# A change to a kernel

A Trainium2 kernel in Tile. Each change is traced through the code before it is run; then its result is given, and at the end why.

## The inputs

From the reference program:

~~~python
D_MODEL = 1024
BATCH = 1
SEQ = 512
DEPTH = 1
N_META = 16
HGRN_DK = 128
HGRN_HEADS = D_MODEL // HGRN_DK
HGRN_DV = D_MODEL // HGRN_HEADS
HGRN_WIDTH = HGRN_HEADS * HGRN_DK
CHUNK = 64
POOL_WINDOWS = (2, 4, 8, 16)
POOL_GROUPS = len(POOL_WINDOWS)
POOL_GROUP_DIM = 128
POOL_WIDTH = POOL_GROUPS * POOL_GROUP_DIM
D_FF = -(-8 * D_MODEL // (3 * 256)) * 256
EPS = 1e-6
SPLIT_SIZES = (HGRN_WIDTH, HGRN_WIDTH, HGRN_HEADS * HGRN_DV, HGRN_HEADS * HGRN_DV,
               POOL_WIDTH, D_MODEL, D_MODEL)
SPLIT_POINTS = tuple(int(v) for v in np.cumsum(SPLIT_SIZES)[:-1])
IN_WIDTH = int(sum(SPLIT_SIZES))
kernel_name = "hgrn2_pool_gated_hybrid"
_drawn_inputs = setup_inputs
def setup_inputs(seed: int = 0) -> dict:
    key = jax.random.key(seed)
    ks = jax.random.split(key, 17)
    f32 = jnp.float32
    def w(k, shape, fan_in):
        return jax.random.normal(k, shape, f32) * (fan_in ** -0.5)
    def gain(k, shape):
        return 1.0 + 0.02 * jax.random.normal(k, shape, f32)
    return {
        "x": jax.random.normal(ks[0], (BATCH, SEQ, D_MODEL), f32),
        "meta_tokens": jax.random.normal(ks[1], (N_META, D_MODEL), f32),
        "norm_mix_g": gain(ks[2], (DEPTH, D_MODEL)),
        "w_in": w(ks[3], (DEPTH, D_MODEL, IN_WIDTH), D_MODEL),
        "lb_raw": 0.5 * jax.random.normal(ks[4], (DEPTH + 1, HGRN_WIDTH), f32),
        "hgrn_norm_g": gain(ks[5], (DEPTH, HGRN_DV)),
        "pool_w": w(ks[6], (DEPTH, POOL_GROUPS, POOL_GROUP_DIM, POOL_GROUP_DIM), POOL_GROUP_DIM),
        "pool_scale": gain(ks[7], (DEPTH, POOL_WIDTH)),
        "w_branch_a": w(ks[8], (DEPTH, HGRN_HEADS * HGRN_DV, D_MODEL), HGRN_HEADS * HGRN_DV),
        "w_branch_b": w(ks[9], (DEPTH, POOL_WIDTH, D_MODEL), POOL_WIDTH),
        "w_out": w(ks[10], (DEPTH, D_MODEL, D_MODEL), D_MODEL),
        "norm_ffn_g": gain(ks[11], (DEPTH, D_MODEL)),
        "w_ffn_gate": w(ks[12], (DEPTH, D_MODEL, D_FF), D_MODEL),
        "w_ffn_up": w(ks[13], (DEPTH, D_MODEL, D_FF), D_MODEL),
        "w_ffn_down": w(ks[14], (DEPTH, D_FF, D_MODEL), D_FF),
        "norm_final_g": gain(ks[15], (D_MODEL,)),
    }
def setup_inputs(seed=0):
    import zlib
    import numpy as np
    out = dict(_drawn_inputs(seed))
    spreads = {}
    factors = {'meta_tokens': 2.872,
     'norm_mix_g': 4.128,
     'lb_raw': 3.059,
     'hgrn_norm_g': 23.577,
     'pool_scale': 22.086,
     'norm_ffn_g': 15.952,
     'norm_final_g': 8.171}
    for name, (base, spread) in spreads.items():
        noise = np.random.default_rng([zlib.crc32(name.encode()), seed]).standard_normal(out[name].shape)
        drawn = base * np.exp(spread * noise) if base else spread * noise
        out[name] = __import__('jax').numpy.asarray(drawn.astype(out[name].dtype))
    for name, factor in factors.items():
        out[name] = (out[name] * factor).astype(out[name].dtype)
    return out
~~~

## The kernel

This version passes the check below.

~~~python
from contextlib import ExitStack
import concourse.bass as bass
import concourse.tile as tile
from concourse import mybir
from concourse.masks import make_identity
from concourse._compat import with_exitstack
F32 = mybir.dt.float32
F32R = mybir.dt.float32r
I32 = mybir.dt.int32
AF = mybir.ActivationFunctionType
ALU = mybir.AluOpType
AX = mybir.AxisListType
P = 128
D = 1024
T = 512
NM = 16
TT = T + NM
TR = 576
KT = D // P
NH = 8
NG = 4
NC = T // P
POOL = 512
DFF = 2816
NF = DFF // P
EPS = 1e-6
O_Q, O_F, O_I, O_OG, O_P, O_GA, O_GB = 0, 1024, 2048, 3072, 4096, 4608, 5632
def f32(ap):
    return ap.bitcast(F32)
@with_exitstack
def hybrid_layer(ctx: ExitStack, tc: tile.TileContext, x, meta_tokens, norm_mix_g, w_in, lb_raw,
                 hgrn_norm_g, pool_w, pool_scale, w_branch_a, w_branch_b, w_out, norm_ffn_g,
                 w_ffn_gate, w_ffn_up, w_ffn_down, norm_final_g, out):
    nc = tc.nc
    cst = ctx.enter_context(tc.tile_pool(name="cst", bufs=1))
    wp = ctx.enter_context(tc.tile_pool(name="wp", bufs=3))
    big = ctx.enter_context(tc.tile_pool(name="big", bufs=1))
    g4 = ctx.enter_context(tc.tile_pool(name="g4", bufs=22))
    sm = ctx.enter_context(tc.tile_pool(name="sm", bufs=2))
    psm = ctx.enter_context(tc.tile_pool(name="psm", bufs=5, space=bass.MemoryType.PSUM))
    psh = ctx.enter_context(tc.tile_pool(name="psh", bufs=3, space=bass.MemoryType.PSUM))
    w_in = w_in[0]
    w_branch_a, w_branch_b, w_out = w_branch_a[0], w_branch_b[0], w_out[0]
    w_ffn_gate, w_ffn_up, w_ffn_down = w_ffn_gate[0], w_ffn_up[0], w_ffn_down[0]
    def g4t(name, dt=F32, shape=(P, 1024)):
        return g4.tile(list(shape), dt, tag="g4", name=name)
    def t5(name, cols=T):
        return sm.tile([P, TT], F32, tag="t5", name=name, bufs=8)[:, 0:cols]
    def bank(pool, name):
        return pool.tile([P, 512], F32, tag=pool.name, name=name)
    xt = []
    for c in range(NC):
        t = g4t(f"x{c}")
        xt.append(t)
    xm = g4t("xm")
    gmb = g4t("gmb")
    prow = cst.tile([32, P], F32, name="prow")
    pw = cst.tile([P, 4, P], F32, name="pw")
    def load_x(c):
        nc.sync.dma_start(xt[c], x[0, c * P:(c + 1) * P, :])
    ident = cst.tile([P, P], F32, name="ident")
    make_identity(nc, ident)
    mhalf = cst.tile([P, 4], F32, name="mhalf")
    nc.gpsimd.memset(mhalf, -0.5)
    mask = cst.tile([P, 5, 16], F32, name="mask")
    ones = cst.tile([P, 32], F32, name="ones")
    nc.vector.memset(ones, 1.0)
    maski = mask.bitcast(I32)
    def make_masks():
        for m, (h, step, hi) in enumerate(((1, 2, 0), (1, 2, 1), (2, 4, 1), (4, 8, 3), (8, 16, 7))):
            wide = sm.tile([P, 4, 16], F32, tag="mw", name=f"mw{m}", bufs=1)
            nc.gpsimd.memset(wide, 1.0)
            v = wide.rearrange("p c (b h) -> p c b h", h=h)
            for op_lo in (True, False):
                nc.gpsimd.affine_select(out=v, in_=v, compare_op=ALU.is_ge, fill=0.0, base=0 if op_lo else hi,
                                        pattern=[[-32, 4], [-step, 16 // h], [0, h]] if op_lo else
                                        [[32, 4], [step, 16 // h], [0, h]],
                                        channel_multiplier=1 if op_lo else -1)
            nc.vector.reduce_sum(mask[:, m, :], wide.rearrange("p c b -> p b c"), axis=AX.X)
    class Weights:
        def __init__(self):
            self.src, self.raw, self.parts, self.used = [], [], [], 0
        def add(self, src, kt, cols):
            self.src.append((src, kt, cols))
        def load(self, n):
            while len(self.raw) < min(n, len(self.src)):
                i = len(self.raw)
                src, kt, cols = self.src[i]
                raw = wp.tile([P, kt, cols], F32, tag="wr", name=f"wr{i}")
                nc.sync.dma_start(raw, src.rearrange("(k p) c -> p k c", p=P))
                self.raw.append(raw)
        def split(self, n):
            n = min(n, len(self.src))
            self.load(n)
            while len(self.parts) < n:
                self.high()
                self.low()
        def high(self):
            i = len(self.parts)
            _, kt, cols = self.src[i]
            h = wp.tile([P, kt, cols], F32R, tag="wh", name=f"wh{i}")
            nc.scalar.copy(out=h, in_=self.raw[i])
            self.parts.append([h])
        def low(self, eng=nc.vector):
            i = len(self.parts) - 1
            _, kt, cols = self.src[i]
            l = wp.tile([P, kt, cols], F32R, tag="wl", name=f"wl{i}")
            eng.tensor_sub(l, self.raw[i], f32(self.parts[i][0]))
            self.parts[i].append(l)
        def get(self, ahead=1):
            i = self.used
            self.used += 1
            self.split(i + 1 + ahead)
            self.load(i + 3 + ahead)
            return self.parts[i]
    W = Weights()
    def add_rows(w, rows, c0, cols, kn):
        for r in range(0, rows, kn * P):
            W.add(w[r:r + kn * P, c0:c0 + cols], kn, cols)
    def mm3(ps, sh, sl, mh, ml, first=True, last=True):
        nc.tensor.matmul(ps, sh, mh, start=first, stop=False)
        nc.tensor.matmul(ps, sh, ml, start=False, stop=False)
        nc.tensor.matmul(ps, sl, mh, start=False, stop=last)
    def rstd_of(ss, n, dim, name, rows=P):
        r = sm.tile([P, 4], F32, tag="rstd", name=name, bufs=6)
        nc.gpsimd.tensor_scalar(out=r[:rows, :n], in0=ss[:rows], scalar1=1.0 / dim, scalar2=EPS,
                                op0=ALU.mult, op1=ALU.add)
        nc.gpsimd.tensor_tensor(out=r[:rows, :n], in0=r[:rows, :n], in1=mhalf[:rows, :n], op=ALU.pow)
        return r
    def add_branch_b(j):
        add_rows(w_in, D, O_GB + j * 256, 256, 4)
        add_rows(w_branch_b, POOL, j * 256, 256, 4)
    def add_group(g):
        for o in (O_F, O_I, O_Q):
            add_rows(w_in, D, o + g * 256, 256, 4)
    add_group(0)
    for j in range(2):
        add_rows(w_in, D, O_P + j * 256, 256, 4)
    add_group(1)
    add_branch_b(0)
    add_branch_b(1)
    add_group(2)
    add_branch_b(2)
    add_group(3)
    add_branch_b(3)
    for j in range(4):
        add_rows(w_in, D, O_OG + j * 256, 256, 4)
    for j in range(4):
        add_rows(w_in, D, O_GA + j * 256, 256, 4)
        add_rows(w_branch_a, D, j * 256, 256, 4)
    for half in range(2):
        add_rows(w_out, D, half * 512, 512, 2)
    for j in range(NF // 2):
        add_rows(w_ffn_gate, D, j * 256, 256, 4)
        add_rows(w_ffn_up, D, j * 256, 256, 4)
    for half in range(2):
        add_rows(w_ffn_down, DFF, half * 512, 512, 2)
    nTh = big.tile([P, KT, TR], F32R, tag="bigA", name="nTh")
    nTl = big.tile([P, KT, TR], F32R, tag="bigB", name="nTl")
    def squares(src, rows, name):
        sq = g4t(f"sq_{name}")
        ss = sm.tile([P, 1], F32, tag="ss", name=f"ss_{name}", bufs=4)
        nc.scalar.activation(sq[:rows], src[:rows], AF.Square, accum_out=ss[:rows])
        return rstd_of(ss, 1, D, f"r_{name}", rows)
    def scale_rows(src, r, rows, gb, name):
        n = g4t(f"n_{name}")
        for q in range(2):
            qs = slice(q * 512, (q + 1) * 512)
            nc.vector.scalar_tensor_tensor(out=n[:rows, qs], in0=src[:rows, qs], scalar=r[:rows, 0:1],
                                           in1=gb[:rows, qs], op0=ALU.mult, op1=ALU.mult)
        return n
    def norm_rows(src, rows, gb, name):
        return scale_rows(src, squares(src, rows, name), rows, gb, name)
    def transposes(n, rows, name, q, pool=psh):
        ps = bank(pool, f"tp_{name}{q}")
        for j in range(4):
            k = 4 * q + j
            nc.tensor.transpose(ps[:, j * P:j * P + rows], n[:rows, k * P:(k + 1) * P],
                                ident[:rows, :rows])
        return ps.rearrange("p (k t) -> p k t", t=P)[:, :, :rows]
    def high_part(v, rows, th, col, q):
        nc.scalar.copy(out=th[:, 4 * q:4 * q + 4, col:col + rows], in_=v)
    def low_part(v, rows, th, tl, col, q):
        nc.vector.tensor_sub(tl[:, 4 * q:4 * q + 4, col:col + rows], v,
                             f32(th[:, 4 * q:4 * q + 4, col:col + rows]))
    def to_feature_major(n, rows, th, tl, col, name):
        for q in range(2):
            v = transposes(n, rows, name, q)
            high_part(v, rows, th, col, q)
            low_part(v, rows, th, tl, col, q)
    load_x(0)
    nc.sync.dma_start(gmb, norm_mix_g[0].partition_broadcast(P))
    load_x(1)
    W.load(1)
    nc.sync.dma_start(prow[0:16], lb_raw.rearrange("l (h p) -> (l h) p", p=P))
    nc.sync.dma_start(prow[16:20], pool_scale.rearrange("l (h p) -> (l h) p", p=P))
    nc.sync.dma_start(prow[20:21], hgrn_norm_g)
    nc.sync.dma_start(prow[21:29], norm_mix_g.rearrange("l (h p) -> (l h) p", p=P))
    load_x(2)
    W.load(2)
    nc.sync.dma_start(xm[:NM], meta_tokens)
    load_x(3)
    W.load(3)
    nc.sync.dma_start(pw, pool_w[0].rearrange("g c d -> c g d"))
    par = cst.tile([P, 93], F32, name="par")
    lmx = cst.tile([P, 8], F32, name="lmx")
    le = cst.tile([P, 16], F32, name="le")
    lb = cst.tile([P, 8], F32, name="lb")
    oml = cst.tile([P, 8], F32, name="oml")
    pscale = par[:, 16:20]
    hgain = par[:, 20:21]
    def load_parameters():
        pps = bank(psm, "pps")
        nc.tensor.transpose(pps[:, 0:29], prow[0:29, :], ident[0:29, 0:29])
        nc.vector.tensor_copy(par[:, 0:29], pps[:, 0:29])
    def parameters():
        nc.vector.tensor_tensor(lmx, par[:, 0:8], par[:, 8:16], ALU.max)
        nc.vector.tensor_sub(le[:, 0:8], par[:, 0:8], lmx)
        nc.vector.tensor_sub(le[:, 8:16], par[:, 8:16], lmx)
        nc.scalar.activation(le, le, AF.Exp)
        nc.vector.tensor_add(oml, le[:, 0:8], le[:, 8:16])
        nc.vector.reciprocal(oml, oml)
        nc.vector.tensor_mul(lb, le[:, 0:8], oml)
        nc.vector.tensor_scalar(out=oml, in0=lb, scalar1=-1.0, scalar2=1.0, op0=ALU.mult, op1=ALU.add)
    NT = lambda k: (nTh[:, k, 0:TT], nTl[:, k, 0:TT])
    def pair(hs, ls):
        def f(k):
            ts = slice((k % 2) * T, (k % 2 + 1) * T)
            return hs[k // 2][:, ts], ls[k // 2][:, ts]
        return f
    def product(name, mov, nk, done, cuts=((0, T),)):
        pss = [[bank(psm, f"pj_{name}{j}{i}")[:, 0:b - a] for i, (a, b) in enumerate(cuts)] for j in range(2)]
        for k0 in range(0, nk, 4):
            wh, wl = W.get()
            for j in range(2):
                js = slice(j * P, (j + 1) * P)
                for k in range(4):
                    mh, ml = mov(k0 + k)
                    for ps, (a, b) in zip(pss[j], cuts):
                        mm3(ps, wh[:, k, js], wl[:, k, js], mh[:, a:b], ml[:, a:b],
                            k0 + k == 0, k0 + k == nk - 1)
                    yield
                if k0 + 4 == nk:
                    done(j, pss[j])
    CUT = 256
    METAS = ((0, CUT), (CUT, TT))
    oT = [None] * NG
    grp = [None] * NG
    def load_group(g, first=False):
        F, kk, qq = g4t(f"F{g}"), g4t(f"k{g}"), g4t(f"q{g}")
        Fm = sm.tile([P, 2, NM], F32, tag="Fm", name=f"Fm{g}")
        km = sm.tile([P, 2, NM], F32, tag="km", name=f"km{g}")
        vt = big.tile([P, D], F32, tag=f"tok{g}", name=f"v{g}")
        vm = sm.tile([NM, 2 * P], F32, tag="vm", name=f"vm{g}")
        grp[g] = F, kk, qq, Fm, km, vt, vm
        def f_done(hh, ps):
            hd = 2 * g + hh
            p0, p1 = ps
            fv = F[:, hh * T:(hh + 1) * T]
            nc.scalar.activation(fv[:, 0:CUT], p0, AF.Sigmoid)
            nc.scalar.activation(fv[:, CUT:T], p1[:, 0:T - CUT], AF.Sigmoid)
            nc.scalar.activation(Fm[:, hh, :], p1[:, T - CUT:TT - CUT], AF.Sigmoid)
            for t, o in ((fv, kk[:, hh * T:(hh + 1) * T]), (Fm[:, hh, :], km[:, hh, :])):
                nc.vector.tensor_scalar(out=t, in0=t, scalar1=oml[:, hd:hd + 1],
                                        scalar2=lb[:, hd:hd + 1], op0=ALU.mult, op1=ALU.add)
                nc.vector.tensor_scalar(out=o, in0=t, scalar1=-1.0, scalar2=1.0,
                                        op0=ALU.mult, op1=ALU.add)
        if first:
            yield from first_product(f_done)
        else:
            yield from product(f"f{g}", NT, KT, f_done, METAS)
        vT = []
        def v_done(hh, ps):
            t = t5(f"vT{g}{hh}", TT)
            nc.scalar.copy(out=t[:, 0:CUT], in_=ps[0])
            nc.scalar.copy(out=t[:, CUT:TT], in_=ps[1])
            vT.append(t)
        yield from product(f"v{g}", NT, KT, v_done, METAS)
        def q_done(hh, ps):
            sg = t5(f"sgq{g}{hh}")
            nc.scalar.activation(sg, ps[0], AF.Sigmoid)
            nc.vector.tensor_mul(qq[:, hh * T:(hh + 1) * T], ps[0], sg)
        for i, _ in enumerate(product(f"q{g}", NT, KT, q_done)):
            yield
            if i in (4, 5):
                pt = bank(psh, f"pvt{g}{i}")
                for c2 in range(2):
                    for hh in range(2):
                        c = 2 * (i - 4) + c2
                        nc.tensor.transpose(pt[:, c2 * 256 + hh * P:c2 * 256 + (hh + 1) * P],
                                            vT[hh][:, c * P:(c + 1) * P], ident)
                nc.scalar.copy(out=vt[:, (i - 4) * 512:(i - 3) * 512], in_=pt)
            elif i == 6:
                pt = bank(psh, f"pvm{g}")
                for hh in range(2):
                    nc.tensor.transpose(pt[:NM, hh * P:(hh + 1) * P], vT[hh][:, T:TT], ident)
                nc.vector.tensor_copy(vm, pt[:NM, 0:2 * P])
    def first_product(done):
        pss = [[bank(psm, f"pj_f0{j}{i}")[:, 0:b - a] for i, (a, b) in enumerate(METAS)] for j in range(2)]
        order = {mybir.EngineType.PE, mybir.EngineType.Activation, mybir.EngineType.DVE, mybir.EngineType.Pool}
        mk = tc.manual_schedule(engines=order)
        mk.__enter__()
        warm = bank(psh, "warm")
        for i in range(30):
            nc.tensor.transpose(warm[:, 0:P], ident, ident)
        def hl(v, rows, col, q):
            high_part(v, rows, nTh, col, q)
            low_part(v, rows, nTh, nTl, col, q)
        def part(i, b, passes=range(3)):
            a, e = METAS[i]
            h, l = W.parts[b]
            for p in passes:
                for j in range(2):
                    js = slice(j * P, (j + 1) * P)
                    for k in range(4):
                        mh, ml = NT(4 * b + k)
                        nc.tensor.matmul(pss[j][i], (h, l, h)[p][:, k, js], (mh, mh, ml)[p][:, a:e],
                                         start=b == 0 and p == 0 and k == 0, stop=b == 1 and p == 2 and k == 3)
        r0 = squares(xt[0], P, "x0")
        r1 = squares(xt[1], P, "x1")
        n0 = scale_rows(xt[0], r0, P, gmb, "x0")
        v00 = transposes(n0, P, "x0", 0)
        v01 = transposes(n0, P, "x0", 1)
        high_part(v00, P, nTh, 0, 0)
        high_part(v01, P, nTh, 0, 1)
        n1 = scale_rows(xt[1], r1, P, gmb, "x1")
        low_part(v00, P, nTh, nTl, 0, 0)
        low_part(v01, P, nTh, nTl, 0, 1)
        W.high()
        W.low(nc.gpsimd)
        hl(transposes(n1, P, "x1", 0), P, P, 0)
        hl(transposes(n1, P, "x1", 1), P, P, 1)
        r2 = squares(xt[2], P, "x2")
        load_parameters()
        part(0, 0)
        W.high()
        W.low()
        n2_ = scale_rows(xt[2], r2, P, gmb, "x2")
        r3 = squares(xt[3], P, "x3")
        rm = squares(xm, NM, "m")
        part(0, 1, (0, 1))
        n3 = scale_rows(xt[3], r3, P, gmb, "x3")
        nm_ = g4t("n_m")
        nc.vector.tensor_scalar(out=nm_[:NM], in0=xm[:NM], scalar1=rm[:NM, 0:1], scalar2=None, op0=ALU.mult)
        v20 = transposes(n2_, P, "x2", 0)
        v21 = transposes(n2_, P, "x2", 1)
        high_part(v20, P, nTh, 2 * P, 0)
        high_part(v21, P, nTh, 2 * P, 1)
        part(0, 1, (2,))
        mt = g4t("mt")[:, 0:KT * NM].rearrange("p (k t) -> p k t", t=NM)
        tm = bank(psh, "tp_m").rearrange("p (k t) -> p k t", t=NM)[:, 0:KT, :]
        for k in range(KT):
            nc.tensor.transpose(tm[:, k, :], nm_[:NM, k * P:(k + 1) * P], ident[:NM, :NM])
        nc.vector.tensor_tensor(mt, tm, par[:, 21:29].unsqueeze(2).to_broadcast([P, KT, NM]), ALU.mult)
        nc.scalar.copy(out=nTh[:, :, T:TT], in_=mt)
        low_part(v20, P, nTh, nTl, 2 * P, 0)
        low_part(v21, P, nTh, nTl, 2 * P, 1)
        hl(transposes(n3, P, "x3", 0), P, 3 * P, 0)
        hl(transposes(n3, P, "x3", 1), P, 3 * P, 1)
        nc.vector.tensor_sub(nTl[:, :, T:TT], mt, f32(nTh[:, :, T:TT]))
        parameters()
        W.high()
        W.low()
        part(1, 0)
        part(1, 1)
        W.used = 2
        W.load(5)
        for j in range(2):
            done(j, pss[j])
        make_masks()
        mk.__exit__(None, None, None)
        yield
    def halves(ap, h):
        v = ap.rearrange("p (b two h) -> p b two h", two=2, h=h)
        return v[:, :, 0, :], v[:, :, 1, :]
    def totals(t, h, n, out):
        a, b = halves(t, 1)
        nc.vector.tensor_mul(out, a[:, :, 0], b[:, :, 0])
    def widen(t, h, k, q=None):
        a, b = halves(t, 1)
        if q is not None:
            q1 = halves(q, h)[1]
            nc.vector.tensor_tensor(q1, q1, a.to_broadcast(list(q1.shape)), ALU.mult)
        k0 = halves(k, h)[0]
        nc.vector.tensor_tensor(k0, k0, b.to_broadcast(list(k0.shape)), ALU.mult)
    def hgrn(g):
        F, kk, qq, Fm, km, vt, vm = grp[g]
        scT, Q, tt = g4t(f"scT{g}"), g4t(f"Q{g}"), g4t(f"tt{g}")
        tot = {1: F}
        off = 0
        for h in (2, 4, 8, 16, 32, 64, 128):
            tot[h] = tt[:, off:off + 1024 // h]
            off += 1024 // h
        nc.vector.tensor_mul(Q, qq, F)
        M2 = g4t(f"M2{g}").rearrange("p (w c) -> p w c", c=32)
        dS = t5(f"dS{g}", 256).rearrange("p (i c) -> p i c", c=32)
        E = t5(f"E{g}")
        qe, qo = halves(qq, 1)
        ke = halves(kk, 1)[0]
        nc.vector.tensor_mul(E, qe[:, :, 0], ke[:, :, 0])
        nc.scalar.copy(out=M2[:, :, 0:16], in_=qo[:, :, 0].rearrange("p (w b) -> p w b", b=16))
        totals(F, 1, 1024, tot[2])
        kmf = km.rearrange("p a m -> p (a m)")
        tm = Fm.rearrange("p a m -> p (a m)")
        for h in (1, 2, 4, 8):
            widen(tm, h, kmf)
            if h < 8:
                t2 = sm.tile([P, 16 // h], F32, tag="tm", name=f"tm{g}_{h}")
                totals(tm, h, 32 // h, t2)
                tm = t2
        yield
        sc4 = scT.rearrange("p (i c) -> p i c", c=P)
        nc.gpsimd.memset(scT, 0.0)
        wins = [(i, c) for i in range(8) for c in range(4)]
        def masked(m, h):
            return maski[:, m, :].rearrange("p (b h) -> p b h", h=h).unsqueeze(1).to_broadcast([P, 8, 16 // h, h])
        for h in (1, 2, 4, 8, 16, 32, 64):
            ps = bank(psh, f"psc{g}_{h}")
            if h == 1:
                for c in range(4):
                    nc.tensor.matmul(ps[32 * c:32 * c + 32, 0:P], ones, E.rearrange(
                        "p (i w b) -> p i w b", i=8, w=4)[:, :, c, :], start=True, stop=True)
            elif h <= 8:
                n = 32 if h == 2 else 16
                for i, c in wins:
                    o = (4 * i + c) * 32
                    mv = M2[:, 4 * i + c, :] if h == 2 else halves(Q[:, o:o + 32], h)[1]
                    nc.tensor.matmul(ps[32 * c:32 * c + 32, i * n:(i + 1) * n], kk[:, o:o + 32], mv,
                                     start=True, stop=True)
            else:
                m = min(h, 32)
                for i in range(8):
                    for b in range(0, P, 2 * h):
                        o = i * P + b
                        for a in range(0, h, m):
                            nc.tensor.matmul(ps[b + a:b + a + m, i * h:(i + 1) * h], kk[:, o + a:o + a + m],
                                             Q[:, o + h:o + 2 * h], start=True, stop=True)
            if h == 4:
                pk = bank(psh, f"pkm{g}")
                for hh in range(2):
                    nc.tensor.transpose(pk[:NM, hh * P:(hh + 1) * P], km[:, hh, :], ident)
                kmT = sm.tile([NM, 2 * P], F32, tag="kmT", name=f"kmT{g}", bufs=1)
                nc.vector.tensor_copy(kmT, pk[:NM, 0:2 * P])
            if h == 16:
                pS = bank(psh, f"pS{g}")
                for hh in range(2):
                    hs = slice(hh * P, (hh + 1) * P)
                    nc.tensor.matmul(pS[:, hs], kmT[:, hs], vm[:, hs], start=True, stop=True)
                S = sm.tile([P, 2 * P], F32, tag="S", name=f"S{g}_0", bufs=5)
                nc.vector.tensor_copy(S, pS[:, 0:2 * P])
                Ss = [S]
            widen(tot[h], h, kk, Q)
            if h > 1:
                totals(tot[h], h, 1024 // h, tot[2 * h])
            if h == 1:
                nc.scalar.copy(out=M2[:, :, 16:32].rearrange("p w (b h) -> p w b h", h=2),
                               in_=halves(Q, 2)[1].rearrange("p (w b) h -> p w b h", b=8))
                nc.vector.tensor_tensor(dS[:, :, 0:32:2], ps[:, 0:P].rearrange("p (i b) -> p i b", i=8),
                                        mask[:, 0, :].unsqueeze(1).to_broadcast([P, 8, 16]), ALU.mult)
            elif h <= 8:
                v = ps[:, 0:256 if h == 2 else P].rearrange("p (i c) -> p i c", i=8)
                if h == 2:
                    nc.vector.tensor_tensor(dS[:, :, 1:32:2], v[:, :, 0:16],
                                            mask[:, 1, :].unsqueeze(1).to_broadcast([P, 8, 16]), ALU.mult)
                    v = v[:, :, 16:32]
                nc.vector.copy_predicated(
                    dS.rearrange("p i (b two h) -> p i b two h", two=2, h=h)[:, :, :, 1, :],
                    masked({2: 2, 4: 3, 8: 4}[h], h), v.rearrange("p i (b h) -> p i b h", h=h))
                if h == 8:
                    for c in range(4):
                        nc.scalar.copy(out=sc4[32 * c:32 * c + 32, :, 32 * c:32 * c + 32],
                                       in_=dS[32 * c:32 * c + 32])
            else:
                for b in range(0, P, 2 * h):
                    nc.scalar.copy(out=sc4[b:b + h, :, b + h:b + 2 * h],
                                   in_=ps[b:b + h, 0:8 * h].rearrange("p (i c) -> p i c", i=8))
            yield
        khT = g4t(f"khT{g}")
        pt = [bank(psh, f"pkt{g}_{i}") for i in range(2)]
        for c in range(3):
            for hh in range(2):
                nc.tensor.transpose(pt[c // 2][:, (c % 2) * 256 + hh * P:(c % 2) * 256 + (hh + 1) * P],
                                    kk[:, hh * T + c * P:hh * T + (c + 1) * P], ident)
        nc.scalar.copy(out=khT[:, 0:512], in_=pt[0])
        nc.scalar.copy(out=khT[:, 512:768], in_=pt[1][:, 0:256])
        yield
        pU = [bank(psh, f"pU{g}_{i}") for i in range(2)]
        for c in range(3):
            for hh in range(2):
                nc.tensor.matmul(pU[c // 2][:, (c % 2) * 256 + hh * P:(c % 2) * 256 + (hh + 1) * P],
                                 khT[:, c * 256 + hh * P:c * 256 + (hh + 1) * P],
                                 vt[:, c * 256 + hh * P:c * 256 + (hh + 1) * P], start=True, stop=True)
        for c in range(3):
            S2 = sm.tile([P, 2 * P], F32, tag="S", name=f"S{g}_{c + 1}", bufs=5)
            for hh in range(2):
                hs = slice(hh * P, (hh + 1) * P)
                e = hh * 4 + c
                nc.vector.scalar_tensor_tensor(
                    out=S2[:, hs], in0=Ss[c][:, hs], scalar=tot[128][:, e:e + 1],
                    in1=pU[c // 2][:, (c % 2) * 256 + hh * P:(c % 2) * 256 + (hh + 1) * P],
                    op0=ALU.mult, op1=ALU.add)
            Ss.append(S2)
        yield
        on = g4t(f"on{g}")
        for cp in range(2):
            po = bank(psh, f"po{g}_{cp}")
            for c2 in range(2):
                c = 2 * cp + c2
                for hh in range(2):
                    dst = po[:, c2 * 256 + hh * P:c2 * 256 + (hh + 1) * P]
                    ts = slice(hh * T + c * P, hh * T + (c + 1) * P)
                    nc.tensor.matmul(dst, Q[:, ts], Ss[c][:, hh * P:(hh + 1) * P], start=True, stop=False)
                    nc.tensor.matmul(dst, scT[:, ts], vt[:, c * 256 + hh * P:c * 256 + (hh + 1) * P],
                                     start=False, stop=True)
            sq = t5(f"osq{g}_{cp}")
            nc.scalar.activation(sq, po, AF.Square)
            ss = sm.tile([P, 4], F32, tag="oss", name=f"oss{g}_{cp}")
            nc.vector.reduce_sum(ss, sq.rearrange("p (i e) -> p i e", e=P), axis=AX.X)
            r = rstd_of(ss, 4, P, f"or{g}_{cp}")
            nc.vector.tensor_tensor(on[:, cp * 512:(cp + 1) * 512].rearrange("p (i e) -> p i e", e=P),
                                    po.rearrange("p (i e) -> p i e", e=P),
                                    r[:, 0:4].unsqueeze(2).to_broadcast([P, 4, P]), ALU.mult)
        yield
        og = g4t(f"oT{g}")
        for hh in range(2):
            pt = bank(psh, f"pot{g}_{hh}")
            for c in range(4):
                nc.tensor.transpose(pt[:, c * P:(c + 1) * P], on[:, c * 256 + hh * P:c * 256 + (hh + 1) * P], ident)
            nc.scalar.activation(og[:, hh * T:(hh + 1) * T], pt, AF.Copy, scale=hgain)
        oT[g] = og
    ybh, ybl, mB = [None] * 2, [None] * 2, [None] * 4
    pls = [None] * 4
    def pool_sums(i):
        def p_done(j, ps):
            g = 2 * i + j
            win = 2 << g
            p0, p1 = ps
            u = t5(f"u{g}", TT)
            nc.scalar.copy(out=u[:, NM:NM + CUT], in_=p0)
            nc.scalar.copy(out=u[:, NM + CUT:TT], in_=p1[:, 0:T - CUT])
            nc.scalar.copy(out=u[:, 0:NM], in_=p1[:, T - CUT:TT - CUT])
            s, lo = u, 0
            for e in range(g + 1):
                st = 1 << e
                lo2 = lo + st if e < g else NM
                s2 = t5(f"us{g}_{e}", TT)
                nc.vector.tensor_add(s2[:, lo2:TT], s[:, lo2:TT], s[:, lo2 - st:TT - st])
                s, lo = s2, lo2
            pl = t5(f"pl{g}")
            nc.vector.scalar_tensor_tensor(out=pl, in0=s[:, NM:TT], scalar=1.0 / win, in1=u[:, NM:TT],
                                           op0=ALU.mult, op1=ALU.subtract)
            pls[g] = pl
        yield from product(f"p{i}", NT, KT, p_done, METAS)
    def pool_mix(i):
        ybh[i], ybl[i] = g4t(f"ybh{i}", F32R), g4t(f"ybl{i}", F32R)
        for j in range(2):
            g = 2 * i + j
            py = bank(psm, f"py{g}")
            nc.tensor.matmul(py, pw[:, g, :], pls[g], start=True, stop=True)
            yh = ybh[i][:, j * T:(j + 1) * T]
            nc.scalar.activation(yh, py, AF.Copy, scale=pscale[:, g:g + 1])
            nc.vector.scalar_tensor_tensor(out=ybl[i][:, j * T:(j + 1) * T], in0=py,
                                           scalar=pscale[:, g:g + 1], in1=f32(yh),
                                           op0=ALU.mult, op1=ALU.subtract)
            yield
    def gates(name):
        sgs = []
        def done(i, ps):
            sg = t5(f"sg{name}{i}")
            nc.scalar.activation(sg, ps[0], AF.Sigmoid)
            sgs.append(sg)
        return sgs, done
    def branch_b(j):
        sgs, done = gates(f"b{j}")
        yield from product(f"gb{j}", NT, KT, done)
        mB[j] = g4t(f"mB{j}")
        yield from product(f"b{j}", pair(ybh, ybl), 4, lambda i, ps: nc.vector.tensor_mul(
            mB[j][:, i * T:(i + 1) * T], ps[0], sgs[i]))
    yah, yal = [None] * 4, [None] * 4
    def gate_a(j):
        yah[j], yal[j] = g4t(f"yah{j}", F32R), g4t(f"yal{j}", F32R)
        def done(i, ps):
            sg, ya = t5(f"sgo{j}{i}"), t5(f"ya{j}{i}")
            ts = slice(i * T, (i + 1) * T)
            nc.scalar.activation(sg, ps[0], AF.Sigmoid)
            nc.vector.tensor_mul(ya, ps[0], sg)
            nc.vector.tensor_mul(ya, ya, oT[j][:, ts])
            nc.scalar.copy(out=yah[j][:, ts], in_=ya)
            nc.vector.tensor_sub(yal[j][:, ts], ya, f32(yah[j][:, ts]))
        yield from product(f"og{j}", NT, KT, done)
    def chain(*gens):
        for s in gens:
            yield from s
    def run(gen):
        for _ in gen:
            pass
    def weave(a, b, n):
        for _ in a:
            for _ in range(n):
                next(b, None)
        run(b)
    run(load_group(0, True))
    weave(hgrn(0), chain(pool_sums(0), pool_sums(1), pool_mix(0), load_group(1)), 7)
    weave(hgrn(1), chain(pool_mix(1), branch_b(0), branch_b(1), load_group(2)), 9)
    weave(hgrn(2), chain(branch_b(2), load_group(3)), 6)
    weave(hgrn(3), chain(branch_b(3), gate_a(0), gate_a(1), gate_a(2)), 6)
    run(gate_a(3))
    mh, ml = [None] * 4, [None] * 4
    def merge(j):
        sgs, done = gates(f"a{j}")
        yield from product(f"ga{j}", NT, KT, done)
        mh[j], ml[j] = g4t(f"mh{j}", F32R), g4t(f"ml{j}", F32R)
        def a_done(i, ps):
            ts = slice(i * T, (i + 1) * T)
            m = t5(f"m{j}{i}")
            nc.vector.tensor_mul(m, ps[0], sgs[i])
            nc.vector.tensor_add(m, m, mB[j][:, ts])
            nc.scalar.copy(out=mh[j][:, ts], in_=m)
            nc.vector.tensor_sub(ml[j][:, ts], m, f32(mh[j][:, ts]))
        yield from product(f"a{j}", pair(yah, yal), KT, a_done)
    for j in range(4):
        run(merge(j))
    def token_major(nk, st, evac, name, together=3, cut=False):
        nb = nk // 2
        for half in range(2):
            halved = cut and half == 1
            ps = [bank(psm, f"p{name}{half}_{c}") for c in range(NC)]
            p2 = bank(psh, f"p{name}_h") if halved else None
            def part(c, b, w, ends=None):
                if ends is None and halved and c == NC - 1:
                    part(c, b, w, (0, 256))
                    part(c, b, w, (256, 512))
                    return
                a, e = ends or (0, 512)
                pt = (p2 if a > 0 else ps[c])[:, 0:e - a]
                for k in range(2):
                    kk = 2 * b + k
                    sh, sl = st(kk)
                    cs = slice(c * P, (c + 1) * P)
                    first, last = kk == 0, kk == nk - 1
                    nc.tensor.matmul(pt, sh[:, cs], w[0][:, k, a:e], start=first, stop=False)
                    nc.tensor.matmul(pt, sh[:, cs], w[1][:, k, a:e], start=False, stop=False)
                    nc.tensor.matmul(pt, sl[:, cs], w[0][:, k, a:e], start=False, stop=last)
            nl = together if half == 1 else 1
            for b in range(nb - nl):
                w = W.get()
                for c in range(NC):
                    part(c, b, w)
            ws = [W.get(min(1, nl - 1 - i)) for i in range(nl)]
            for c in range(NC):
                if halved and c == NC - 1:
                    for a, pt in ((0, ps[c]), (256, p2)):
                        for i in range(nl):
                            part(c, nb - nl + i, ws[i], (a, a + 256))
                        evac(half, c, pt, a, a + 256)
                    break
                for i in range(nl):
                    part(c, nb - nl + i, ws[i])
                evac(half, c, ps[c])
    h1, xr = [], []
    for c in range(NC):
        t = g4t(f"xr{c}")
        nc.sync.dma_start(t, x[0, c * P:(c + 1) * P, :])
        xr.append(t)
        h1.append(big.tile([P, D], F32, tag=f"tok{c}", name=f"h1_{c}"))
    gfb = g4t("gfb")
    nc.sync.dma_start(gfb, norm_ffn_g[0].partition_broadcast(P))
    n2h = big.tile([P, KT, T], F32R, tag="bigA", name="n2h")
    n2l = big.tile([P, KT, T], F32R, tag="bigB", name="n2l")
    n2 = [None] * NC
    def ev_out(half, c, ps):
        hs = slice(half * 512, (half + 1) * 512)
        nc.vector.tensor_add(h1[c][:, hs], ps, xr[c][:, hs])
        if half == 1:
            n2[c] = norm_rows(h1[c], P, gfb, f"h{c}")
            if c > 0:
                to_feature_major(n2[c - 1], P, n2h, n2l, (c - 1) * P, f"h{c - 1}")
    token_major(KT, pair(mh, ml), ev_out, "o")
    N2 = lambda k: (n2h[:, k, :], n2l[:, k, :])
    hidh, hidl = [], []
    for j in range(NF // 2):
        sgs = []
        def g_done(i, ps):
            sg = t5(f"sf{j}{i}")
            nc.scalar.activation(sg, ps[0], AF.Silu)
            sgs.append(sg)
        if j == 0:
            ws = [W.get(1 - i) for i in range(2)]
            pss = [bank(psm, f"pj_fg0{i}") for i in range(2)]
            for a in (0, 256):
                if a:
                    to_feature_major(n2[3], P, n2h, n2l, 3 * P, "h3")
                for i in range(2):
                    for k in range(KT):
                        w, cs = ws[k // 4], slice(i * P, (i + 1) * P)
                        mv, lv = N2(k)
                        mm3(pss[i][:, a:a + 256], w[0][:, k % 4, cs], w[1][:, k % 4, cs],
                            mv[:, a:a + 256], lv[:, a:a + 256], k == 0, k == KT - 1)
            for i in range(2):
                g_done(i, [pss[i]])
        else:
            run(product(f"fg{j}", N2, KT, g_done))
        hidh.append(g4t(f"hidh{j}", F32R))
        hidl.append(g4t(f"hidl{j}", F32R))
        def u_done(i, ps):
            ts = slice(i * T, (i + 1) * T)
            hv = t5(f"hv{j}{i}")
            nc.vector.tensor_mul(hv, ps[0], sgs[i])
            nc.scalar.copy(out=hidh[j][:, ts], in_=hv)
            nc.vector.tensor_sub(hidl[j][:, ts], hv, f32(hidh[j][:, ts]))
        run(product(f"fu{j}", N2, KT, u_done))
    gnb = big.tile([P, D], F32, tag="bigA", name="gnb")
    nc.sync.dma_start(gnb, norm_final_g.partition_broadcast(P))
    fss = [cst.tile([P, 3], F32, name=f"fss{c}") for c in range(NC)]
    def finish(c, i):
        ss = sm.tile([P, 1], F32, tag="ss", name=f"fs{c}", bufs=4)
        nc.vector.tensor_add(ss, fss[c][:, 0:1], fss[c][:, i:i + 1])
        r = rstd_of(ss, 1, D, f"fr{c}")
        for q in range(2):
            qs = slice(q * 512, (q + 1) * 512)
            if q == 0 and c == NC - 1:
                nc.scalar.activation(h1[c][:, qs], h1[c][:, qs], AF.Copy, scale=r[:, 0:1])
            else:
                nc.vector.scalar_tensor_tensor(out=h1[c][:, qs], in0=h1[c][:, qs], scalar=r[:, 0:1],
                                               in1=gnb[:, qs], op0=ALU.mult, op1=ALU.mult)
            nc.sync.dma_start(out[0, c * P:(c + 1) * P, qs], h1[c][:, qs])
    def ev_down(half, c, ps, a=0, e=512):
        hs = slice(half * 512 + a, half * 512 + e)
        nc.vector.tensor_add(h1[c][:, hs], ps[:, 0:e - a], h1[c][:, hs])
        sq = t5(f"fsq{half}{c}{a}", e - a)
        i = 0 if half == 0 else 1 if a == 0 else 2
        nc.scalar.activation(sq, h1[c][:, hs], AF.Square, accum_out=fss[c][:, i:i + 1])
        if half == 0:
            if c == NC - 1:
                nc.vector.tensor_mul(h1[c][:, 0:512], h1[c][:, 0:512], gnb[:, 0:512])
        elif c < NC - 2:
            finish(c, 1)
        elif c == NC - 1 and a == 0:
            finish(c - 1, 1)
            nc.vector.tensor_add(fss[c][:, 0:1], fss[c][:, 0:1], fss[c][:, 1:2])
        elif c == NC - 1:
            finish(c, 2)
    token_major(NF, pair(hidh, hidl), ev_down, "d", cut=True)
_INS = ['x', 'meta_tokens', 'norm_mix_g', 'w_in', 'lb_raw', 'hgrn_norm_g', 'pool_w', 'pool_scale',
        'w_branch_a', 'w_branch_b', 'w_out', 'norm_ffn_g', 'w_ffn_gate', 'w_ffn_up', 'w_ffn_down',
        'norm_final_g']
_OUTS = [((1, 512, 1024), 'float32')]
def kernel(**inputs):
    import numpy as _np
    import concourse.bacc as _bacc
    import concourse.tile as _tile
    from concourse import mybir as _mybir
    from concourse.bass_utils import run_bass_kernel_spmd as _run
    nc = _bacc.Bacc("TRN2", target_bir_lowering=False, num_devices=1)
    arrays, args = {}, []
    for name in _INS:
        a = _np.ascontiguousarray(inputs[name])
        arrays[f"in_{name}_dram"] = a
        args.append(nc.dram_tensor(f"in_{name}_dram", a.shape, _mybir.dt.from_np(a.dtype), kind="ExternalInput").ap())
    for i, (shape, dtype) in enumerate(_OUTS):
        dt = _mybir.dt.from_np(_np.dtype(dtype))
        args.append(nc.dram_tensor(f"out_{i}_dram", shape, dt, kind="ExternalOutput").ap())
    with _tile.TileContext(nc) as tc:
        hybrid_layer(tc, *args)
    r = _run(nc, [arrays], core_ids=[0])
    got = tuple(r.results[0][f"out_{i}_dram"] for i in range(len(_OUTS)))
    return got[0]
~~~

## The check

Each version is built for the chip and then run in the instruction-level simulator with its race detector on. The run must end, and the outputs must be finite and agree with the reference within bounds. A version can fail by a data race, a semaphore race, a deadlock, NaN or inf, wrong values, a read of memory that it has not written, or a refusal by the build. The simulator fills memory that was never written with NaN and refuses most reads of bytes that still belong to an earlier tile. Tile gives a tile its slot at its first write; tiles of one tag take their slots in the order in which the code first writes them, while other ready work may be reordered; a deadlock over slots is found when the kernel is built.

## Change 1, to the kernel above

~~~diff
--- before.py
+++ after.py
@@ -1,4 +1,5 @@
 from contextlib import ExitStack
+from functools import partial
 import concourse.bass as bass
 import concourse.tile as tile
 from concourse import mybir
@@ -79,7 +80,7 @@
             nc.vector.reduce_sum(mask[:, m, :], wide.rearrange("p c b -> p b c"), axis=AX.X)
     class Weights:
         def __init__(self):
-            self.src, self.raw, self.parts, self.used = [], [], [], 0
+            self.src, self.raw, self.parts, self.used, self.own = [], [], [], 0, 10 ** 6
         def add(self, src, kt, cols):
             self.src.append((src, kt, cols))
         def load(self, n):
@@ -91,6 +92,8 @@
                 self.raw.append(raw)
         def split(self, n):
             n = min(n, len(self.src))
+            if len(self.parts) <= self.own:
+                n = min(n, self.own)
             self.load(n)
             while len(self.parts) < n:
                 self.high()
@@ -151,6 +154,8 @@
     for half in range(2):
         add_rows(w_out, D, half * 512, 512, 2)
     for j in range(NF // 2):
+        if j == 1:
+            W.own = len(W.src)
         add_rows(w_ffn_gate, D, j * 256, 256, 4)
         add_rows(w_ffn_up, D, j * 256, 256, 4)
     for half in range(2):
@@ -668,28 +673,150 @@
     n2h = big.tile([P, KT, T], F32R, tag="bigA", name="n2h")
     n2l = big.tile([P, KT, T], F32R, tag="bigB", name="n2l")
     n2 = [None] * NC
+    BQ = [[None] * 2 for _ in range(2)]
+    def norm2(c):
+        for q in range(2):
+            if c % 2 == 0:
+                BQ[q][c // 2] = g4t(f"bq{q}{c // 2}").rearrange("p (k t) -> p k t", t=256)
+            v = transposes(n2[c], P, f"h{c}", q)
+            high_part(v, P, n2h, c * P, q)
+            low_part(v, P, n2h, n2l, c * P, q)
+            nc.scalar.copy(out=BQ[q][c // 2][:, :, (c % 2) * P:(c % 2 + 1) * P], in_=v)
     def ev_out(half, c, ps):
         hs = slice(half * 512, (half + 1) * 512)
         nc.vector.tensor_add(h1[c][:, hs], ps, xr[c][:, hs])
         if half == 1:
             n2[c] = norm_rows(h1[c], P, gfb, f"h{c}")
             if c > 0:
-                to_feature_major(n2[c - 1], P, n2h, n2l, (c - 1) * P, f"h{c - 1}")
+                norm2(c - 1)
     token_major(KT, pair(mh, ml), ev_out, "o")
     N2 = lambda k: (n2h[:, k, :], n2l[:, k, :])
-    hidh, hidl = [], []
+    hv = []
+    TH, TL = [None] * 4, [None] * 4
+    def combinations():
+        flat = lambda ap: ap.rearrange("p k t -> p (k t)")
+        b11, b12, b21, b22 = (flat(BQ[q][t]) for q in range(2) for t in range(2))
+        raw = [g4t(f"T{i}") for i in range(4)]
+        for i, (a, b) in ((0, (b12, b11)), (1, (b22, raw[0])), (2, (b22, b12)), (3, (b21, raw[1]))):
+            nc.vector.tensor_sub(raw[i], a, b)
+        for i in (1, 0, 2, 3):
+            h, l = g4t(f"Th{i}", F32R), g4t(f"Tl{i}", F32R)
+            nc.scalar.copy(out=h, in_=raw[i])
+            nc.vector.tensor_sub(l, raw[i], f32(h))
+            TH[i], TL[i] = (t.rearrange("p (k t) -> p k t", t=256) for t in (h, l))
+    def quarter(q, t):
+        return lambda k: (n2h[:, 4 * q + k, t * 256:(t + 1) * 256], n2l[:, 4 * q + k, t * 256:(t + 1) * 256])
+    def combined(i):
+        return lambda k: (TH[i][:, k, :], TL[i][:, k, :])
+    def operands(u, b):
+        made = {}
+        def tiles(x):
+            h = wp.tile([P, 2, 4, P], F32R, tag="wh", name=f"uh{u}{x}")
+            l = wp.tile([P, 2, 4, P], F32R, tag="wl", name=f"ul{u}{x}")
+            made[x] = h, l
+            return h, l
+        cols = lambda i, j: W.raw[b + i][:, :, j * P:(j + 1) * P]
+        def sums(x):
+            if x == 1:
+                made["s"] = s = g4t(f"s21_{u}").rearrange("p (i k c) -> p i k c", i=2, c=P)
+                nc.vector.tensor_add(s[:, 1], cols(0, 1), cols(1, 1))
+                nc.vector.tensor_sub(s[:, 0], s[:, 1], cols(0, 0))
+            elif x == 2:
+                made["d"] = s = g4t(f"s34_{u}").rearrange("p (i k c) -> p i k c", i=2, c=P)
+                nc.vector.tensor_sub(s[:, 0], cols(0, 0), cols(0, 1))
+                nc.vector.tensor_sub(s[:, 1], cols(1, 0), made["s"][:, 0])
+                W.load(b + 4)
+        def sources(x):
+            h, l = made[x]
+            if x == 0:
+                return [(h[:, i], l[:, i], cols(i, 0)) for i in range(2)]
+            if x == 3:
+                return [(h[:, 0], l[:, 0], cols(1, 1))]
+            return [(h, l, made["s" if x == 1 else "d"])]
+        def high(x):
+            if x == 0:
+                W.load(b + 2)
+            tiles(x)
+            for h, l, v in sources(x):
+                nc.scalar.copy(out=h, in_=v)
+        def low(x):
+            for h, l, v in sources(x):
+                nc.vector.tensor_sub(l, v, f32(h))
+            if x == 3:
+                W.parts += [None, None]
+                W.used = b + 2
+                W.load(b + 5)
+        return [(partial(sums, x), partial(high, x), partial(low, x)) for x in range(4)], made
+    def unit(u, made, last):
+        r1, r2, r3 = bank(psm, f"r1_{u}")[:, 0:256], bank(psm, f"r2_{u}")[:, 0:256], bank(psh, f"r3_{u}")[:, 0:256]
+        keep = [t5(f"kp{u}{i}") for i in range(2)]
+        c = [t5(f"c{u}{i}") for i in range(2)]
+        L, R = slice(0, 256), slice(256, 512)
+        def p(x, i, ps, mov, first):
+            h, l = made[x]
+            for k in range(4):
+                mh, ml = mov(k)
+                for n, (w, m) in enumerate(((h, mh), (h, ml), (l, mh))):
+                    nc.tensor.matmul(ps, w[:, i, k, :], m, start=first and k + n == 0, stop=k == 3 and n == 2,
+                                     skip_group_check=True)
+        def y0():
+            p(0, 0, r1, quarter(0, 0), True)
+            nc.scalar.copy(out=keep[0][:, L], in_=r1)
+            p(0, 1, r2, quarter(1, 0), True)
+            nc.vector.tensor_add(c[0][:, L], r2, keep[0][:, L])
+        def y1():
+            p(1, 0, r1, combined(1), False)
+            nc.scalar.copy(out=keep[0][:, R], in_=r1)
+            p(1, 1, r3, combined(0), True)
+            nc.scalar.copy(out=keep[1][:, L], in_=r3)
+        def y2():
+            p(2, 0, r1, combined(2), False)
+            nc.scalar.copy(out=keep[1][:, R], in_=r1)
+            p(2, 1, r3, quarter(1, 1), False)
+            nc.vector.tensor_add(c[0][:, R], r3, keep[0][:, R])
+            nc.vector.tensor_add(c[1][:, R], keep[1][:, R], keep[1][:, L])
+        def y3():
+            p(3, 0, r1, combined(3), False)
+            last(r1, c)
+        return [y0, y1, y2, y3]
+    def plain(u, b, last):
+        made, pss = {}, []
+        def high(i):
+            W.load(b + i + 1)
+            W.high()
+            made[i] = W.parts[b + i]
+        def low(i):
+            W.low()
+            W.used = b + i + 1
+            W.load(b + i + 4)
+        def use(i):
+            def f():
+                if i == 0:
+                    pss.extend(bank(psm, f"pu{u}{j}") for j in range(2))
+                wh, wl = made[i]
+                for j in range(2):
+                    for k in range(4):
+                        mv, lv = N2(4 * i + k)
+                        mm3(pss[j], wh[:, k, j * P:(j + 1) * P], wl[:, k, j * P:(j + 1) * P], mv, lv,
+                            i + k == 0, i == 1 and k == 3)
+                if i == 1:
+                    last(pss)
+            return f
+        return [(lambda: None, partial(high, i), partial(low, i)) for i in range(2)], [use(0), use(1)]
+    steps = []
     for j in range(NF // 2):
         sgs = []
         def g_done(i, ps):
             sg = t5(f"sf{j}{i}")
             nc.scalar.activation(sg, ps[0], AF.Silu)
             sgs.append(sg)
+        hv.append(g4t(f"hv{j}") if j == 0 else None)
         if j == 0:
             ws = [W.get(1 - i) for i in range(2)]
             pss = [bank(psm, f"pj_fg0{i}") for i in range(2)]
             for a in (0, 256):
                 if a:
-                    to_feature_major(n2[3], P, n2h, n2l, 3 * P, "h3")
+                    norm2(3)
                 for i in range(2):
                     for k in range(KT):
                         w, cs = ws[k // 4], slice(i * P, (i + 1) * P)
@@ -698,17 +825,53 @@
                             mv[:, a:a + 256], lv[:, a:a + 256], k == 0, k == KT - 1)
             for i in range(2):
                 g_done(i, [pss[i]])
+            run(product(f"fu{j}", N2, KT, lambda i, ps: nc.vector.tensor_mul(
+                hv[0][:, i * T:(i + 1) * T], ps[0], sgs[i])))
+            combinations()
+            continue
+        def g_last(r1, c, sgs=sgs):
+            nc.scalar.activation(c[0], c[0], AF.Silu)
+            nc.scalar.activation(c[1][:, 0:256], r1, AF.Silu)
+            nc.scalar.activation(c[1][:, 256:512], c[1][:, 256:512], AF.Silu)
+            sgs.extend(c)
+        def u_last(r1, c, j=j, sgs=sgs):
+            hv[j] = g4t(f"hv{j}")
+            nc.vector.tensor_mul(hv[j][:, 0:T], c[0], sgs[0])
+            nc.vector.tensor_mul(hv[j][:, T + 256:2 * T], c[1][:, 256:512], sgs[1][:, 256:512])
+            nc.vector.tensor_mul(hv[j][:, T:T + 256], r1, sgs[1][:, 0:256])
+        def u_plain(pss, j=j, sgs=sgs):
+            hv[j] = g4t(f"hv{j}")
+            for i in range(2):
+                nc.vector.tensor_mul(hv[j][:, i * T:(i + 1) * T], pss[i], sgs[i])
+        b = W.own + 4 * (j - 1)
+        makes, made = operands(f"g{j}", b)
+        steps += zip(makes, unit(f"g{j}", made, g_last))
+        if True:
+            makes, made = operands(f"u{j}", b + 2)
+            steps += zip(makes, unit(f"u{j}", made, u_last))
         else:
-            run(product(f"fg{j}", N2, KT, g_done))
+            steps += zip(*plain(f"u{j}", b + 2, u_plain))
+    mk = tc.manual_schedule(engines={mybir.EngineType.PE, mybir.EngineType.Activation, mybir.EngineType.DVE})
+    mk.__enter__()
+    def prepare(n, what):
+        if n < len(steps):
+            steps[n][0][what]()
+    for n in range(-3, len(steps)):
+        prepare(n + 3, 0)
+        for what in (1, 2):
+            if n + 2 >= 0:
+                prepare(n + 2, what)
+        if n + 2 >= len(steps):
+            W.split(len(W.parts) + 1)
+        if n >= 0:
+            steps[n][1]()
+    mk.__exit__(None, None, None)
+    hidh, hidl = [], []
+    for j in range(NF // 2):
         hidh.append(g4t(f"hidh{j}", F32R))
         hidl.append(g4t(f"hidl{j}", F32R))
-        def u_done(i, ps):
-            ts = slice(i * T, (i + 1) * T)
-            hv = t5(f"hv{j}{i}")
-            nc.vector.tensor_mul(hv, ps[0], sgs[i])
-            nc.scalar.copy(out=hidh[j][:, ts], in_=hv)
-            nc.vector.tensor_sub(hidl[j][:, ts], hv, f32(hidh[j][:, ts]))
-        run(product(f"fu{j}", N2, KT, u_done))
+        nc.scalar.copy(out=hidh[j], in_=hv[j])
+        nc.vector.tensor_sub(hidl[j], hv[j], f32(hidh[j]))
     gnb = big.tile([P, D], F32, tag="bigA", name="gnb")
     nc.sync.dma_start(gnb, norm_final_g.partition_broadcast(P))
     fss = [cst.tile([P, 3], F32, name=f"fss{c}") for c in range(NC)]
~~~

### Trace

1. The hunks in diff order.
 - Import of `partial`. `Weights.own` is a new cap in `split`, set to `len(W.src)` before the j=1 gate weights.
 - `BQ`, `norm2`: four new fp32 `g4` tiles holding unsplit transposed activations, written from `psh` banks.
 - `combinations`: four raw `T` tiles and eight `Th`/`Tl` tiles, all tag `g4`.
 - `operands`: tiles of tags `wh`, `wl` as [P,2,4,P]; `s21`, `s34` in `g4`; loads of `wr`.
 - `unit`: banks r1, r2 (`psm`) and r3 (`psh`); four `t5` tiles.
 - `plain`: dead behind `if True`.
 - j loop: `hv[j]` moves from `t5` halves to a whole `g4` tile, one per j.
 - `manual_schedule` over PE, ACT and DVE drives `steps`.
 - A new loop makes `hidh[j]`, `hidl[j]` (`g4`) from `hv[j]` after all units.

2. Is the seven-product algebra right? Let a11=cols(0,0), a12=cols(1,0), a21=cols(0,1), a22=cols(1,1).
 - Activations: raw0=b12-b11, raw1=b22-raw0, raw2=b22-b12, raw3=b21-raw1.
 - Weights: s[:,1]=a21+a22, s[:,0]=that-a11; then d[:,0]=a11-a21, d[:,1]=a12-s[:,0].
 - y0 gives r1=P1 and c0 left=a11·b11+a12·b21.
 - y1 adds S2·T2 to r1 (kept in keep0 R) and puts S1·T1 in r3 (kept in keep1 L).
 - y2 adds S3·T3 to r1, adds S4·b22 to r3, and forms c0 right=r3+keep0 R and c1 right=keep1 R+keep1 L.
 - y3 adds a22·(b21-T2), leaving C21 in r1.
 These are Winograd's four outputs. `u_last` writes [0:T], [T+256:2T] and [T:T+256], which covers all of `hv[j]`. Values close.

3. Do the accumulation flags hold when r1 is read and then added to? `start=first and k + n == 0` sets the clearing flag once for r1, in y0. Later calls on r1 pass `first=False`. By the Trainium skill's PSUM page, a matmul without that flag adds where the bit is set, and ACT or DVE reads leave the bits alone; a synchronised mid-group read is allowed. r1, r2 and r3 are separate banks, so no clear hits another group. `p(2, 1, r3, ...)` adds onto P5 as meant. Closed.

4. Are raw weights present when `sums(1)` reads them? The last `get` before the units has i=own-1. `split(own+1)` is cut to own, and after `load(own+3)` raw own, own+1 and own+2 exist. At n=-2, `prepare(1, 0)` reads own and own+1: present. Middle unit, base b+2: `sums(1)` needs b+3, created by `W.load(b + 4)` in the previous `sums(2)`. Present.
 Slots (3): raw b+3 needs b free. Its last read is `cols(0, 0) - cols(0, 1)`, emitted just before. Raw b+4 needs b+1 free, last read in `low(3)`, just before `W.load(b + 5)`. Closed.

5. Can `wh`/`wl` (3 slots) lock under the fixed order? Step s makes its pair at n=s-2, before use(s-2). Live pairs are s-2, s-1 and s, and s-3 was used in the preceding trip. The evacuations of use(s-3) on ACT are emitted before high(s). The tail has 20 units of 4, so 80 steps. At n=78 and n=79, `W.split(len(W.parts) + 1)` makes pairs own+40 and own+41, with 78, 79 and then 79 live. `W.used` is own+40, which matches `w_ffn_down`. No lock.

6. `t5` has 8 slots. An up unit holds the gate's two c tiles, two keeps and its own two c's, six in all. The next gate unit adds four, but the old ones are released by `u_last` in the preceding step. PSUM needs two `psm` banks and one `psh` bank per unit; the next unit's banks fit in 5 and 3. Closed. Sizes of `wh`/`wl` stay at 4096 bytes, so SBUF does not grow.

7. `g4` has `bufs=22`, unchanged. Live tiles during the output projection: mh/ml 8, xr 4, gfb 1, BQ 4, at most two n and one sq, making 20. It fits.
 During `combinations`: BQ 4, hv0 1, raw 4, Th/Tl 8, making 17. It fits.
 During units at j=10: Th/Tl 8, hv0..hv9 10, s21 and s34 2, making 20. When hv10 is written: 8+11=19. It fits.

8. Does the final conversion loop fit? NF=2816/128=22, so `range(NF // 2)` has 11 trips. At entry hv0..hv10 are live, 11 tiles; Th/Tl can be free.
 - j=0: `nc.scalar.copy(out=hidh[j], in_=hv[j])` makes 12. `tensor_sub(hidl[j], hv[j], f32(hidh[j]))` makes 13, then hv0 frees, leaving 12.
 - j=5: 10 hid tiles and 6 hv on entry, 16; peak 18; leaves 17.
 - j=9: 18 hid and 2 hv, 20; peak 22; hv9 frees, leaving 21.
 - j=10: 20 hid and hv10 is 21; `hidh[10]` makes 22; `hidl[10]` needs a 23rd.
 The subtraction reads `hv[10]` and `hidh[10]` while writing `hidl[10]`, so hv10 cannot be released first.

9. Could a hid tile free earlier and let the 23rd in? The last readers of hid0..hid9 are in `token_major(NF, pair(hidh, hidl), ev_down, "d", cut=True)`, and each half reads every one of them. A release of hid0 needs its half 1 reads.
 - Half 1 needs four fresh `psm` accumulators while half 0 holds four of five. Those are released only by `evac(half, c, ps[c])` of half 0.
 - That evacuation follows the matmul at kk=21, whose `sl` is `hidl[10]`.
 - The half 1 weights likewise need `wh` slots held by half 0 blocks; the block with kk=20, 21 (b=10) waits for `hidl[10]`.
 So hidl10 waits for a hid slot, the hid slot waits for half 1, half 1 waits for half 0, and half 0 waits for hidl10. Reordering of ready work does not open this ring, since every edge is a data or slot dependency.

10. Does a constant of the passing code disagree? There `hv` was `t5(f"hv{j}{i}")`, outside `g4`, so the 22 hid tiles filled exactly 22 slots. The moved `hv` supplies the extra tile. The count of 23 stands.

11. Remaining places. `norm2` copies `v` into BQ on ACT and subtracts on DVE from the same bank; Tile orders same-bank pairs. `norm2(3)` runs before `combinations()`, and c=0..2 in `ev_out`, so all BQ quarters are written. For x=3 only `h[:, 0]` is written and only i=0 is read. `gnb` reuses `bigA` after the last N2 reader, which does not depend on the hid tiles. The definition behind `skip_group_check` is not printed, so nothing is rested on it.

12. Weighing: the algebra, banks and weight rings close. The one fault is the `g4` shortage at j=10, met on every schedule, when slots are assigned during the build, before any simulated value. The forecast is a slot deadlock found at build.

Verdict before the run: it deadlocks (chance of passing: 3 in 100).

### Result

The version deadlocked.

~~~text
DeadlockException: Deadlock detected!
Tile hidl10_7686 (needed by I-7688, InstTensorTensor from kernel.py::874) is waiting for a slot of tag 'g4' of pool 'g4' (bufs=22); all of that tag's slots are held by hidh0_7645, hidh10_7685, hidh1_7649, hidh2_7653, hidh3_7657, hidh4_7661, hidh5_7665, hidh6_7669, hidh7_7673, hidh8_7677, hidh9_7681, hidl0_7646, hidl1_7650, hidl2_7654, hidl3_7658, hidl4_7662, hidl5_7666, hidl6_7670, hidl7_7674, hidl8_7678, hidl9_7682, hv10_7640.
Tile wh129_8079 (needed by I-8080, InstTensorCopy from kernel.py::105) is waiting for a slot of tag 'wh' of pool 'wp' (bufs=3); all of that tag's slots are held by wh126_7965, wh127_8037, wh128_8041.
Tile pd1_1_8033 (needed by I-8055, InstMatmult from kernel.py::646) is waiting for a slot of tag 'psm' of pool 'psm' (bufs=5); all of that tag's slots are held by pd0_0_7695, pd0_1_7696, pd0_2_7697, pd0_3_7698, pd1_0_8032.
Tile wr132_8119 (needed by I-8120, InstDMACopy from kernel.py::91) is waiting for a slot of tag 'wr' of pool 'wp' (bufs=3); all of that tag's slots are held by wr129_8045, wr130_8047, wr131_8083.
If the tiles on a line above must be live at the same time, raise bufs= for their tag or give some of them another tag.
  line 926, in kernel: with _tile.TileContext(nc) as tc:
~~~

## Trying a fix

Steps 8 and 9 found it: `hidl10` is the 23rd `g4` tile beside `hv10` and 21 hid tiles at bufs=22; the `wh`, `psm` and `wr` waits follow. The cure needs one 4 KiB place outside `g4`: `bigB`, free once `n2l` is read, costs no SBUF, where a 23rd buffer would.

~~~diff
--- before.py
+++ after.py
@@ -870,5 +870,6 @@
     for j in range(NF // 2):
         hidh.append(g4t(f"hidh{j}", F32R))
-        hidl.append(g4t(f"hidl{j}", F32R))
+        hidl.append(g4t(f"hidl{j}", F32R) if j < NF // 2 - 1 else
+                    big.tile([P, D], F32R, tag="bigB", name=f"hidl{j}"))
         nc.scalar.copy(out=hidh[j], in_=hv[j])
         nc.vector.tensor_sub(hidl[j], hv[j], f32(hidh[j]))
~~~

With `hidl10` in `bigB`, `g4` peaks at 22 in trips 9 and 10: 21 hid tiles and `hv10` at the end. `hidl10` waits only for the last reads of `n2l`, in the units before it, and `gnb` has `bigA`. The slot is already 18432 bytes, so no space is added. The remaining risk is a fault the deadlock hid: a race, or the error of the seven-product form. Chance of passing: 88 in 100.

The patched version passed the check.

The run confirms that one tile in `bigB` ends the shortage and that no further fault shows in the check; the patched version was not run on a chip. The patch cures the fault and keeps the whole change. `bigB` stays taken until the down projection has read it. Putting `hv10` there would also do, untested.

## Why change 1 failed

All tiles of tag `g4` share `bufs=22` slots, and a slot returns only after its tile's last access, read or write. The subtraction that writes `hidl[j]` still reads `hv[j]`, so in the final loop the old tile and both new ones must be live together. Both halves of the down projection read every hid tile, so none can leave early.

Before the change `hv` was a `t5` tile. The 22 hid tiles then had the slots of `g4` to themselves, and the moved `hv` took away that exact fit.

On a chip. The build stops while the instructions are being ordered, so no program exists and nothing reaches a chip.

The trace in hindsight. Step 8 decided it, with step 9 closing the ring. The peaks of step 8 recompute: 13, 18 and 22 at j=0, 5 and 9, then 23 at j=10.

Step 9 says too much in one clause: half 1 weights "need `wh` slots held by half 0 blocks". Counting `add_rows` puts `w_ffn_down` at index 116, so half 0 uses 116 to 126. The message's holders are `wh126`, the b=10 block, and `wh127`, `wh128`, which belong to half 1. Only one slot is held by half 0, so the first two blocks of half 1 already have their `wh` tiles and the wait begins at `wh129`. The ring stands without that clause, through `hidl10` and the `psm` banks.

The patched version's pass settles the doubts of steps 2 to 7 within the check. Step 11's `skip_group_check` raised no refusal there either.

To carry over. When a change keeps intermediates in a pool whose later tiles already fill every slot, count the last trip of the conversion loop at the instruction that reads the old tiles and writes the new one. Then ask whether any holder can be released before that write.
